# A change to a kernel

A Trainium2 kernel in raw Bass. Each change is traced through the code before it is run; then its result is given, and at the end why.

## The inputs

From the reference program:

~~~python
D_MODEL = 1024
BATCH = 1
SEQ = 1024
DEPTH = 1
DEC_BATCH = 8
DEC_SEQ = 4
PAST_LEN = 4096
PAGE_SIZE = 128
LRU_WIDTH = 768
LRU_BLOCKS = 12
LRU_BLOCK = LRU_WIDTH // LRU_BLOCKS
CONV_W = 4
RG_C = 8.0
SSM_WIDTH = 512
SSM_GROUP = 16
SSM_GROUPS = SSM_WIDTH // SSM_GROUP
SSM_STATE = 64
ATTN_HEADS = 12
HEAD_DIM = 64
ATTN_WIDTH = ATTN_HEADS * HEAD_DIM
DILATED_GROUPS = ((128, 1), (512, 4), (2048, 16))
W_MAX = max(w for w, _ in DILATED_GROUPS)
Q_BLOCK = 128
N_BRANCH = 3
D_FF = 4 * D_MODEL
IN_COLS = LRU_WIDTH + SSM_WIDTH + 3 * ATTN_WIDTH + N_BRANCH * D_MODEL
SPLITS = (LRU_WIDTH, LRU_WIDTH + SSM_WIDTH, LRU_WIDTH + SSM_WIDTH + ATTN_WIDTH,
          LRU_WIDTH + SSM_WIDTH + 2 * ATTN_WIDTH, LRU_WIDTH + SSM_WIDTH + 3 * ATTN_WIDTH)
RMS_EPS = 1e-6
NEG_INF = -1e30
kernel_name = 'hybrid_rglru_s5_dilated_attn_decode_step'
~~~

The reference program's inputs, by name, type and shape:

~~~text
x_prompt: float32 [1, 1024, 1024]
x_sample: float32 [8, 4, 1024]
state_conv: float32 [1, 8, 3, 768]
state_lru: float32 [1, 8, 768]
state_ssm_re: float32 [1, 8, 32, 64]
state_ssm_im: float32 [1, 8, 32, 64]
cache_k: float32 [1, 8, 2048, 12, 64]
cache_v: float32 [1, 8, 2048, 12, 64]
norm_pre_mix: float32 [1, 1024]
norm_post_mix: float32 [1, 1024]
norm_pre_mlp: float32 [1, 1024]
norm_post_mlp: float32 [1, 1024]
w_in: float32 [1, 1024, 6656]
conv_w: float32 [1, 4, 768]
conv_b: float32 [1, 768]
lru_wr: float32 [1, 12, 64, 64]
lru_br: float32 [1, 12, 64]
lru_wi: float32 [1, 12, 64, 64]
lru_bi: float32 [1, 12, 64]
lru_lambda: float32 [1, 768]
ssm_lambda_re: float32 [1, 32, 64]
ssm_lambda_im: float32 [1, 32, 64]
ssm_log_dt: float32 [1, 32]
ssm_b_re: float32 [1, 32, 64, 16]
ssm_b_im: float32 [1, 32, 64, 16]
ssm_c_re: float32 [1, 32, 16, 64]
ssm_c_im: float32 [1, 32, 16, 64]
ssm_d: float32 [1, 32, 16]
glu_w: float32 [1, 512, 1024]
glu_b: float32 [1, 1024]
w_proj_a: float32 [1, 768, 1024]
w_proj_b: float32 [1, 512, 1024]
w_proj_c: float32 [1, 768, 1024]
w_out: float32 [1, 1024, 1024]
mlp_w1: float32 [1, 1024, 4096]
mlp_w2: float32 [1, 4096, 1024]
~~~

## The kernel

This version passes the check below. Parts that the changes do not touch are left out, as marked.

~~~python
from contextlib import ExitStack
import numpy as np
import concourse.bass as bass
from concourse import mybir
F32 = mybir.dt.float32
F32R = mybir.dt.float32r
ALU = mybir.AluOpType
ACT = mybir.ActivationFunctionType
P = 128
D = 1024
KD = D // P
T = 1024
NB, TS = 8, 4
NS = NB * TS
N = T + NS
# ... lines 16 to 18 left out
HP = HEADS // 2
# ... lines 20 to 40 left out
FCH = 4
# ... lines 42 to 53 left out
UPS = list(range(2, NCH))
SUPER = [1, 2, 3, 0]
T_NAMES = ["11", "t1", "t2", "22", "t3", "21", "t4"]
UP_ORDER = [("11", "11"), ("s1", "t1"), ("s2", "t2"), ("s3", "t3"), ("s4", "22"), ("12", "21"), ("22", "t4")]
DOWN_ORDER = [("11", "11"), ("s2", "t2"), ("s3", "t3"), ("22", "t4"), ("s1", "t1"), ("s4", "22"), ("12", "21")]
NP = len(T_NAMES)
E_DOWN = NP * len(UPS)
E_ALL = E_DOWN + 2 * NP * len(SUPER)
SPARE = E_ALL - 1
HALF, QUART = N // 2, N // 4
# ... lines 64 to 87 left out
QUADS, ROUNDS = NB // 4, HP * NB // 4
# ... lines 89 to 95 left out
for _r in range(ROUNDS):
# ... lines 97 to 101 left out
SIDE.setdefault(S_TICK + S_STEP * (ROUNDS - 2) + 3, []).append(("pair_load", 0))
SIDE.setdefault(S_TICK + S_STEP * (ROUNDS - 1) + 3, []).append(("bias_load", 0))
# ... lines 104 to 146 left out
        self.eng, self.sem, self.n, self.base = eng, sem, 0, 0
# ... lines 148 to 166 left out
class Resumed:
    def __init__(self, sem, left):
        self.sem, self.left = sem, left
def past(eng, r, n):
    if n > 0:
        eng.wait_ge(r.sem, r.left + n)
def hybrid_layer(nc, t):
    v, s, pe = nc.vector, nc.scalar, nc.tensor
    with ExitStack() as ctx:
# ... lines 176 to 225 left out
        QB, KH = 4096, FCH * HALF * 4
# ... lines 227 to 235 left out
        q_b = [{"11": w_raw[:, 0], "22": w_raw[:, 1], "12": quad("B", 0, "q12"), "21": quad("B", QB, "q21"),
                "s1": quad("B", 2 * QB, "q_s1"), "s2": quad("B", 3 * QB, "q_s2")},
               {"11": quad("B", 8 * ROW, "r11"), "21": quad("B", 8 * ROW + QB, "r21"), "22": quad("B", 8 * ROW + 2 * QB, "r22"),
                "s1": quad("B", 8 * ROW + 3 * QB, "r_s1"), "s2": quad("B", 12 * ROW, "r_s2"), "12": quad("B", 12 * ROW + QB, "r12")}]
# ... lines 240 to 244 left out
        def slot(e):
            return spare if e == SPARE else slots[e % 3]
        def sum_of(name):
            return {"s3": "21", "s4": "s1"}.get(name, name)
        def up_source(g, name):
            return q22_odd if name == "22" and g % 2 else q_b[0][sum_of(name)]
        def down_source(u, name):
            return q_b[u][{"s3": "21", "s4": "s2"}.get(name, name)]
# ... lines 253 to 374 left out
        class NormSems:
            def __init__(self, name, tiles):
# ... lines 377 to 382 left out
                if name in ("n_in", "n_pre"):
                    self.hi = sem(name + "_hi")
                    self.lo = sem(name + "_lo")
# ... lines 386 to 402 left out
            sem("at_" + x) for x in ("s", "max", "p", "den", "pn", "t", "even", "odd", "pv", "o"))
        yo_out = sems("yo_out", 2)
        qk_in, vn_in, tab_in = sem("qk_in"), sem("vn_in"), sem("tab_in")
        k_in, v_in = sems("k_in", 2), sems("v_in", 2)
        sa_zero, sa_q, sa_vt, sa_vn, sa_s, sa_masked, sa_nb, sa_p, sa_t, sa_pt, sa_pv, sa_norm, sa_ot, sa_o = (
            sem("sa_" + x) for x in ("zero", "q", "vt", "vn", "s", "masked", "nb", "p", "t", "pt", "pv", "norm", "ot", "o"))
        yos_out = sem("yos_out")
        op_in = sems("op_in", 2)
        glu_in = sem("glu_in")
        op_h, op_l = sem("op_h"), sem("op_l")
        glu_y = sem("glu_y")
        glu_h, glu_l = sem("glu_h"), sem("glu_l")
        gate_in = sems("gate_in", 2)
        merged = sem("merged")
        o_hi, o_lo = sem("o_hi"), sem("o_lo")
        x2_out = sems("x2_out", KD)
        x2_done, x2_in, y_done, y_out = (sem(x) for x in ("x2_done", "x2_in", "y_done", "y_out"))
        go = sem("go")
        last_mm, last_kept, last_rows, y_own = sem("last_mm"), sem("last_kept"), sem("last_rows"), sem("y_own")
        hid_z, hid_f, hid_r = (sem("hid_" + x) for x in ("z", "f", "r"))
        c_last = sem("c_last")
        o_half, out_mm, out_kept = sem("o_half"), sem("out_mm"), sem("out_kept")
        quad_in = [dict(zip(("11", "12", "21", "22"), x)) for x in (
            (Resumed(s0_in, 16), Resumed(bias_in, 16), Resumed(st_out, 32), Resumed(yos_out, 16)),
            (Resumed(qk_in, 32), Resumed(vn_in, 16), Resumed(tab_in, 128), Resumed(s5_par_in, 48)))]
        xq_in, j_in = Resumed(us_in, 16 * 2 * TS), Resumed(lru_in[0], 80 * (T_XA // 2))
        t_raw_in = [Resumed(x, 16 * (S5_N // 2)) for x in ug_in]
# ... lines 430 to 435 stand in the diff
        x_high, x_low = Resumed(d5, 2), Resumed(a5, 4)
        t_high, t_low = Resumed(sa_nb, ROUNDS), Resumed(sa_p, ROUNDS)
        rows_dead, combined = Resumed(sa_masked, ROUNDS), Resumed(sa_t, ROUNDS)
        JOB = len(UPS)
        X_OPS = ["11", "22", "t1", "t2", "t3", "21", "t4"]
        def scratch_rows(x):
            x = x.rearrange("r n -> (r n)")
            return (x[0:P * G * C].rearrange("(x g n) -> x g n", x=P, g=G),
                    x[P * G * C:].rearrange("(r n) -> r n", n=NS))
        u_rows, u_new = scratch_rows(t["u_d"])
        y_rows, y_new = scratch_rows(t["y5_d"])
        def by_group(x):
            return x.rearrange("(t c) g n -> c t g n", c=GC)
        def u_stored(n):
            return 16 * (U_DMAS * min(n, T_U // 2) + max(n - T_U // 2, 0))
        block = ctx.enter_context(nc.Block())
        @block.sync
        def _(sy):
            def weights(i):
                for b in range(2):
                    wait(sy, w_split[b], i)
                    src = t["w"].rearrange("(i b) p k -> i b p k", b=2)
                    src = src[i, b] if isinstance(i, int) else src[bass.ds(i, 1), b].rearrange("a p k -> p (a k)")
                    sy.dma_start(w_raw[:, b], src).then_inc(w_loaded[b], 16)
            def weight_pairs(first, last):
                with sy.Fori(first, last) as i:
                    weights(i)
# ... lines 463 to 533 left out
            def sp_step(name, n):
# ... lines 535 to 573 left out
                elif name == "k_load" and n + 2 < ROUNDS:
                    k_units(n + 2)
                elif name == "v_load":
                    sy.wait_ge(sa_pv, n + 1)
                    for u in range(4 * n + V_RING, min(4 * n + V_RING + 4, 4 * ROUNDS)):
                        v_unit(u)
                elif name == "pair_load":
                    sy.wait_ge(sa_s, ROUNDS - 1)
                    at_load(0)
                elif name == "bias_load":
                    sy.wait_ge(sa_s, ROUNDS)
# ... lines 585 to 611 left out
            sy.wait_ge(sa_o, ROUNDS)
# ... lines 613 to 658 left out
            def row_free(q, k):
                sy.wait_ge(x2_out[k], 16 * (q + 1))
                sy.wait_ge(n_pre.lo, q * KD + k + 1)
# ... lines 662 to 683 left out
            def plain_store(n):
                sy.wait_ge(hid_f, n + 1)
                c, low, k = n // FCH, n % FCH < 2, n // FCH * N + n % 2 * HALF
                for half in range(2):
                    to = hp_d[c][:, n % 2 * HALF:(n % 2 + 1) * HALF] if low and half else h_d[T_NAMES.index(
                        "11" if low else "2" + str(half + 1))][:, k:k + HALF]
# ... lines 690 to 697 left out
            def down_quad(n, u, name):
                c = (int(name[0]) - 1) * FCH * P + (int(name[1]) - 1) * 2 * P
                to = q_b[u][name].rearrange("p (t c k) -> p t c k", t=2, c=2)
# ... lines 701 to 725 left out
            def t_load(j):
                n = NP * SUPER[j // NP] + T_NAMES.index(DOWN_ORDER[j % NP][1])
# ... lines 728 to 737 left out
            for g in range(len(UPS)):
                if g == 0:
                    past(sy, x_low, NP)
                else:
                    past(sy, w_low, NP * g)
# ... lines 743 to 746 left out
                past(sy, w_sum, 4 * g + 3)
                next_quad(g + 1, "11")
                past(sy, w_low, NP * g + 4)
                next_quad(g + 1, "21")
                past(sy, w_low, NP * g + 6)
                next_quad(g + 1, "12")
                if g == JOB - 1:
                    past(sy, entry, E_DOWN - 3)
# ... lines 755 to 757 left out
                for name in MADE_A[0:2 if g == JOB - 1 else 3]:
                    t_store(g, name)
            past(sy, entry, E_DOWN - 1)
            for name in ("11", "21", "22"):
                down_quad(0, 1, name)
            for name in ("11",) + MADE_B:
                t_store(JOB - 1, name)
            past(sy, entry, E_DOWN)
            down_quad(0, 1, "12")
            def job_load(c):
                past(sy, h_out, 32 * STD)
                if c:
                    past(sy, t_out[1], 16 * (4 * JOB + 4 * c))
                else:
                    stored_t(JOB)
                for name in ("22", "12", "11", "21"):
                    src = hp_d[c] if name == "12" else h_d[T_NAMES.index(name)][:, c * N:(c + 1) * N]
                    sy.dma_start(j_t[name], src).then_inc(j_in.sem, 16)
            def job_store(c):
                for n, (name, at) in enumerate((("t3", "22"), ("t1", "12"), ("t2", "11"), ("t4", "21"))):
                    past(sy, t_made, 4 * (JOB + c) + n + 1)
                    sy.dma_start(h_d[T_NAMES.index(name)][:, c * N:(c + 1) * N], j_t[at]).then_inc(t_out[1].sem, 16)
            def nothing():
                pass
            JOBS = {NP: lambda: job_load(0), NP + 4: lambda: job_store(0), NP + 6: lambda: job_load(1), 2 * NP + 3: lambda: job_store(1)}
            for n in range(len(SUPER)):
                for i in range(NP):
                    j = NP * n + i
                    if j + 2 < NP * len(SUPER):
                        if (j + 2) % NP == 0:
                            m = (j + 2) // NP
                            if m + 1 < len(SUPER):
                                stored_t(2 * (m + 1))
                            else:
                                past(sy, t_out[1], 16 * (4 * JOB + 8))
                        t_load(j + 2)
                    JOBS.get(j, nothing)()
                    if n + 1 < len(SUPER):
                        w0, l0 = 4 * len(UPS) + 8 * n, E_DOWN + 2 * NP * n
                        for u in range(2):
                            if i == 2:
# ... lines 799 to 815 stand in the diff
                for k in range(KD):
                    if own_row(q, k):
                        sy.wait_ge(y_own, OWN_ROWS.index(k) + 1)
                    else:
                        sy.wait_ge(y_done, rows_added(q, k + 1))
                    sy.dma_start(t["y"][:, k, last_piece(q)], res_rows[k][:, last_piece(q)]).then_inc(y_out, 16)
            sy.wait_ge(y_out, 16 * KD * LAST_P)
        @block.gpsimd
        def _(pool):
            pool.memset(zeros[:], 0.0).then_inc(w_zero, 1)
            pool.wait_ge(w_zero, 1)
            def low_of(i, b):
                pool.wait_ge(w_half, 2 * i + b + 1)
                pool.tensor_tensor(w_lo[:, b].rearrange("p k m -> p (k m)"), w_raw[:, b],
                                   w_hi[:, b].rearrange("p k m -> p (k m)").bitcast(F32), ALU.subtract).then_inc(w_split[b], 1)
            def split(i, b, used, skip=0, to=None):
                pool.wait_ge(*used)
                pool.wait_ge(w_loaded[b], 16 * (i + 1))
                hi, lo = (w.rearrange("p k m -> p (k m)") for w in (to or (w_hi[:, b], w_lo[:, b])))
                pool.tensor_tensor(hi.rearrange("p (a m) -> p a m", a=2), w_raw[:, b].rearrange("p (a m) -> p a m", a=2), zeros[:].unsqueeze(1).broadcast_to([P, 2, KD * P // 2]), ALU.add).then_inc(w_half, 1)
                pool.wait_ge(w_half, 2 * i + (b + 1 - skip))
                pool.tensor_tensor(lo, w_raw[:, b], hi.bitcast(F32), ALU.subtract).then_inc(w_split[b], 1)
            def pair(i, before, uses, skip=0):
                for b in range(2):
                    split(i, b, (mm_ready[b], uses + 1) if before == SINGLE else (mm_ready[1], uses + (1 + b)), skip)
            def run(first, last):
                kind, u0 = PAIRS[first - 1], USES[first - 1]
                assert all(k == kind for k in PAIRS[first - 1:last - 1])
                if last - first == 1:
                    pair(first, kind, u0)
                else:
                    with pool.Fori(first, last) as i:
# ... lines 848 to 863 left out
            for n in range(KD):
                pool.wait_ge(o_half, n + 1)
                pool.tensor_tensor(out_w[n][1][:].rearrange("p k m -> p (k m)"), w_raw[:, n % 2],
                                   out_w[n][0][:].rearrange("p k m -> p (k m)").bitcast(F32), ALU.subtract).then_inc(w_split[n % 2], 1)
            for n in range(4):
                hi, lo = first_w[n]
                pool.wait_ge(o_half, KD + n + 1)
                pool.tensor_tensor(lo[:].rearrange("p k m -> p (k m)"), w_raw[:, n % 2],
                                   hi[:].rearrange("p k m -> p (k m)").bitcast(F32), ALU.subtract).then_inc(w_split[n % 2], 1)
# ... lines 873 to 875 left out
            def low(e, src):
                hi, lo = (w.rearrange("p k m -> p (k m)") for w in slot(e))
                past(pool, w_high, e + 1)
                pool.tensor_tensor(lo, src, hi.bitcast(F32), ALU.subtract).then_inc(w_low.sem, 1)
            def total(to, a, b, op):
                pool.tensor_tensor(to, a, b, op).then_inc(w_sum.sem, 1)
            for g in range(len(UPS)):
                q = dict(q_b[0])
                q["22"] = up_source(g, "22")
                e, n = NP * g, 4 * g
                low(e, q["11"])
                past(pool, quad_in[g % 2]["22"], 16 * (g // 2 + 1))
                past(pool, quad_in[0]["21"], 16 * (g + 1))
                past(pool, w_low, e - NP + 5)
                total(q["s1"], q["21"], q["22"], ALU.add)
                past(pool, w_sum, n + 1)
                total(q["s2"], q["s1"], q["11"], ALU.subtract)
                low(e + 1, q["s1"])
                past(pool, w_sum, n + 2)
                total(q["21"], q["11"], q["21"], ALU.subtract)
                low(e + 2, q["s2"])
                past(pool, quad_in[0]["12"], 16 * (g + 1))
                past(pool, w_low, e + 2)
                total(q["s1"], q["12"], q["s2"], ALU.subtract)
                past(pool, w_sum, n + 4)
                low(e + 3, q["21"])
                low(e + 4, q["s1"])
                low(e + 5, q["12"])
                low(e + 6, q["22"])
            def quads_in(eng, n, u, name):
                seen = 0
                if u == 0:
                    seen = 16 * (len(UPS) // 2 if name == "22" else len(UPS))
                elif name == "22":
                    seen = 16 * (len(UPS) // 2)
                past(eng, quad_in[u][name], seen + 32 * (n + 1))
            for n in range(len(SUPER)):
# ... lines 913 to 922 stand in the diff
                        past(pool, entry, E_DOWN)
# ... lines 924 to 941 stand in the diff
                    if not own_row(q, k):
                        n = rows_added(q, k)
                        pool.wait_ge(last_rows, n + 1)
                        y = res_rows[k][:, last_piece(q)]
                        pool.tensor_tensor(y, y, ff_tmp[n % 4], ALU.add).then_inc(y_done, 1)
        @block.scalar
        def _(act):
            step = Steps(act, act_own)
            def squares(n, src, ready):
                for k in range(KD):
                    ready(k)
                    wait(act, n.added, k - 1)
                    s.activation(n.t.sq[:, k % 2], src[:, k], ACT.Square).then_inc(n.sq, 1)
            def root(n):
                act.wait_ge(n.sum, 1)
                s.activation(blocks(n.t.rs[:]), pset(0), ACT.Sqrt, bias=EPS, scale=1.0 / D).then_inc(n.rs, 1)
            def high_parts(n):
                for k in range(KD):
                    act.wait_ge(n.h, k + 1)
                    s.activation(op_hi[:, k], n.t.tmp[:, k % 2], ACT.Copy).then_inc(n.hi, 1)
            def weight_high(i, b):
                act.wait_ge(w_loaded[b], 16 * (i + 1))
                s.activation(w_hi[:, b].rearrange("p k m -> p (k m)"), w_raw[:, b], ACT.Copy).then_inc(w_half, 1)
            squares(n_in, acc, lambda k: act.wait_ge(x_in[k], 16))
            for b in range(2):
                weight_high(0, b)
            root(n_in)
# ... lines 969 to 977 left out
            def stage_free(i, b, last):
                act.wait_ge(mm_ready[b], i + 1)
                wait(act, stored[b], last)
# ... lines 981 to 1170 left out
            def mlp_high(q, k):
                act.wait_ge(x2_done, q * KD + k + 1)
                s.activation(mop_hi[:, k, piece(q)], res_p[:, k], ACT.Copy, scale=gains[:, 2, k:k + 1]).then_inc(n_pre.hi, 1)
# ... lines 1174 to 1184 left out
                        for k in AFTER[pos]:
                            mlp_high(q - 1, k)
                            pre_square(q - 1, k)
                    if q == 2 and pos == 3:
                        pre_root(0)
                    if q == 2 and pos in UP_HIGH:
                        up_high(UP_HIGH.index(pos))
            mix_root(2)
            for k in range(KD):
                if k == 2:
                    pre_root(1)
                mlp_high(2, k)
            for k in range(2):
                pre_square(2, k)
            def first_relu(b):
                act.wait_ge(mm_ready[b], USES[P_MLP] + 1)
                s.activation(blocks(relu_t[:, b]), pset(b), ACT.Relu).then_inc(hid_r, 1)
                act.wait_ge(hid_r, b + 1)
                act.sem_inc(mm_free[b], 1)
            def unit(n, src):
                act.wait_ge(hid_z, n + 1)
                past(act, h_out, 32 * n)
                s.activation(stage[:, 1], src, ACT.Square).then_inc(hid_f, 1)
            def x_high_part(name, src):
                n = X_OPS.index(name)
                past(act, x_made, {"11": 1, "22": 2, "21": 4, "t3": 5, "t1": 6, "t2": 7, "t4": 8}[name])
                s.activation(up_op[name][0][:].rearrange("p k n -> p (k n)"), xq[src][:].rearrange("p k n -> p (k n)"),
# ... lines 1212 to 1218 stand in the diff
                    g, name = e // NP, UP_ORDER[e % NP][0]
                    src = up_source(g, name)
                    if name[0] == "s":
                        past(act, w_sum, 4 * g + {"s1": 1, "s2": 2, "s3": 3, "s4": 4}[name])
                    else:
                        past(act, quad_in[g % 2 if name == "22" else 0][name], 16 * ((g // 2 if name == "22" else g) + 1))
                else:
                    n, i, u = (e - E_DOWN) // (2 * NP), (e - E_DOWN) // 2 % NP, e % 2
                    name = DOWN_ORDER[i][0]
                    src = down_source(u, name)
                    if name[0] == "s":
                        past(act, w_sum, 4 * len(UPS) + 8 * n + {"s1": 1 + 2 * u, "s2": 2 + 2 * u, "s3": 5 + u, "s4": 7 + u}[name])
                    else:
                        seen = 16 * (len(UPS) // 2 if name == "22" else (0 if u else len(UPS)))
                        past(act, quad_in[u][name], seen + 32 * (n + 1))
                s.activation(slot(e)[0].rearrange("p k m -> p (k m)"), src, ACT.Copy).then_inc(w_high.sem, 1)
            def t_high_part(j):
                past(act, t_raw_in[j % 2], 16 * (j // 2 + 1))
                past(act, entry, E_DOWN + 2 * (j - 1) if j >= 2 else E_DOWN - NP + 2 + j)
                s.activation(down_op[j % 2][0][:].rearrange("p k n -> p (k n)"), t_raw[j % 2][:].rearrange("p k n -> p (k n)"),
                             ACT.Copy).then_inc(t_high.sem, 1)
            def keep(g, name, x):
                if name == "11":
                    past(act, t_out[0], 16 * 3 * (g - 1))
                    past(act, t_out[1], 16 * 4 * (g - 1))
                else:
                    past(act, t_out[0], 16 * 3 * g)
# ... lines 1246 to 1261 left out
            act.wait_ge(n_pre.lo, KD * NBLK)
# ... lines 1263 to 1284 left out
            for e in range(E_ALL):
                past(act, entry, e + 1 if e < E_ALL - 2 * 2 else 0)
                if e < E_DOWN:
# ... lines 1288 to 1290 left out
                ahead = E_DOWN - 3 <= e < E_DOWN
                if e + 3 < E_ALL and not ahead:
# ... lines 1293 to 1296 left out
                if e < E_DOWN:
# ... lines 1298 to 1301 left out
                if e in (E_DOWN - 3, E_DOWN - 2):
                    t_high_part(e - E_DOWN + 3)
                if e >= E_DOWN and e % 2 and (e - E_DOWN) // 2 + 2 < NP * len(SUPER):
                    t_high_part((e - E_DOWN) // 2 + 2)
# ... lines 1306 to 1316 left out
            past(act, t_out[1], 16 * (4 * JOB + 8))
# ... lines 1318 to 1324 left out
        def _(dve):
# ... lines 1326 to 1343 left out
            def normed_parts(n, src, gain):
                for k in range(KD + 1):
                    if k < KD:
                        wait(dve, n.lo, k - 1)
                        v.scalar_tensor_tensor(out=n.t.tmp[:, k % 2], in0=src[:, k], scalar=gains[:, gain, k:k + 1],
                                               in1=n.t.rstd[:], op0=ALU.mult, op1=ALU.mult).then_inc(n.h, 1)
                    if k:
                        dve.wait_ge(n.hi, k)
                        v.tensor_tensor(op_lo[:, k - 1], n.t.tmp[:, (k - 1) % 2], op_hi[:, k - 1].bitcast(F32),
                                        ALU.subtract).then_inc(n.lo, 1)
# ... lines 1354 to 1381 left out
            def cmul(o, a, b, t1, t2, conj=False, negate_im=False):
                tt(t1, a[0], b[0], ALU.mult)
                tt(t2, a[1], b[1], ALU.mult)
                tt(o[0], t1, t2, ALU.add if conj else ALU.subtract)
                tt(t1, a[0], b[1], ALU.mult)
                tt(t2, a[1], b[0], ALU.mult)
                if negate_im:
                    step(v.scalar_tensor_tensor(out=o[1], in0=t1, scalar=-1.0, in1=t2, op0=ALU.mult, op1=ALU.subtract))
                else:
                    tt(o[1], t1, t2, ALU.subtract if conj else ALU.add)
# ... lines 1392 to 1412 left out
            ts(tiny(8), tiny(8), ROUND, ALU.subtract)
# ... lines 1414 to 1461 left out
            tt(tiny(17), tiny(17), tiny(18), ALU.subtract)
# ... lines 1463 to 1496 left out
            def s5_states(c):
# ... lines 1498 to 1513 left out
                tt(z[1], u1, u2, ALU.subtract)
# ... lines 1515 to 1567 left out
            def sample_work(name, r):
# ... lines 1569 to 1589 left out
                elif name == "values":
# ... lines 1591 to 1593 left out
                    v.tensor_scalar(so[:], ps[:, 6, 0:P], mxs[:, 3:4], None, ALU.mult).then_inc(sa_norm, 1)
# ... lines 1595 to 1652 left out
            for k in range(K_B):
                dve.wait_ge(op_h, k + 1)
                hi, lo = op_hi[:, k].bitcast(F32), op_lo[:, k]
                v.tensor_tensor(lo[:, 0:T].rearrange("p (k t) -> p t k", t=L), glu_src[k][:, 0:T].rearrange("p (t k) -> p t k", t=L),
                                hi[:, 0:T].rearrange("p (k t) -> p t k", t=L), ALU.subtract)
                v.tensor_tensor(lo[:, T:N].rearrange("p (b t) -> p t b", t=TS), glu_src[k][:, T:N].rearrange("p (t b) -> p t b", t=TS),
                                hi[:, T:N].rearrange("p (b t) -> p t b", t=TS), ALU.subtract).then_inc(op_l, 1)
            for n in range(K_B):
# ... lines 1661 to 1668 left out
                v.tensor_tensor(op_lo[:, K_B + n], prod_t[:, 1], op_hi[:, K_B + n].bitcast(F32), ALU.subtract).then_inc(glu_l, 1)
            def low_part(dst_hi, dst_lo, first, k):
                dve.wait_ge(op_h, first + k + 1)
                v.tensor_tensor(dst_lo[:, k], stage[:, k % 2], dst_hi[:, k].bitcast(F32), ALU.subtract).then_inc(op_l, 1)
# ... lines 1673 to 1696 left out
            def out_low_part(k):
                dve.wait_ge(o_hi, k + 1)
                v.tensor_tensor(hid_lo[:, k], acc[:, k], hid_hi[:, k].bitcast(F32), ALU.subtract).then_inc(o_lo, 1)
# ... lines 1700 to 1709 left out
            def last_low(q):
                dve.wait_ge(o_hi, KD + q)
                dve.wait_ge(merged, 3 * KD + q)
                v.tensor_tensor(hid_lo[:, KD - 1, piece(q)], acc[:, KD - 1, piece(q)], hid_hi[:, KD - 1, piece(q)].bitcast(F32),
                                ALU.subtract).then_inc(o_lo, 1)
# ... lines 1715 to 1748 left out
            def mlp_low(q, k):
                x = q * KD + k
                dve.wait_ge(n_pre.hi, x + 1)
                v.scalar_tensor_tensor(out=mop_lo[:, k, piece(q)], in0=res_p[:, k], scalar=gains[:, 2, k:k + 1],
                                       in1=mop_hi[:, k, piece(q)].bitcast(F32), op0=ALU.mult,
                                       op1=ALU.subtract).then_inc(n_pre.lo, 1)
# ... lines 1755 to 1818 left out
            def x_low_part(name, src):
                past(dve, x_high, X_OPS.index(name) + 1)
                hi, lo = up_op[name]
                v.tensor_tensor(flat(lo), flat(xq[src]), flat(hi).bitcast(F32), ALU.subtract).then_inc(x_low.sem, 1)
# ... lines 1823 to 1827 left out
            std_unit(2)
            x_norm("12")
            x_norm("21")
            x_low_part("11", "11")
            dve.wait_ge(mm_ready[0], USES[P_MLP] + 2)
            x_low_part("22", "22")
            x_sum("22", "22", "12", ALU.subtract, 4)
            std_unit(3)
            x_sum("12", "12", "11", ALU.subtract, 5)
            x_low_part("t1", "12")
            std_unit(4)
            x_sum("11", "22", "11", ALU.add, 6)
            x_low_part("t2", "11")
            x_sum("12", "21", "11", ALU.subtract, 7)
            for n in range(5, STD):
                std_unit(n)
            for name, src in (("t3", "22"), ("21", "21"), ("t4", "12")):
                x_low_part(name, src)
            def t_low_part(j):
                past(dve, t_high, j + 1)
                hi, lo = down_op[j % 2]
                v.tensor_tensor(flat(lo), flat(t_raw[j % 2]), flat(hi).bitcast(F32), ALU.subtract).then_inc(t_low.sem, 1)
            def ps_add(e, g, to, other):
                past(dve, entry, e + 1)
                past(dve, kept_act, 2 * g + 2)
                v.tensor_tensor(four(to), four(other), banks(e % 2), ALU.add).then_inc(kept_dve.sem, 1)
                past(dve, kept_dve, 5 * g + e % NP - 1)
            def t_part(n, to, a, b, op):
# ... lines 1856 to 1861 stand in the diff
                past(dve, t_out[1], 16 * 4 * g)
                ps_add(e + 2, g, o12, o11)
                ps_add(e + 3, g, o21, o12)
                tt(o12, o12, o22, ALU.add)
                v.tensor_tensor(o22, o22, o21, ALU.add).then_inc(y22_made.sem, 1)
                ps_add(e + 4, g, o12, o12)
                ps_add(e + 5, g, o11, o11)
# ... lines 1869 to 1882 stand in the diff
                past(dve, j_in, 16 * 4 * (c + 1))
                n = 4 * (JOB + c)
                t_part(n + 1, j_t["22"], j_t["22"], j_t["12"], ALU.subtract)
                t_part(n + 2, j_t["12"], j_t["12"], j_t["11"], ALU.subtract)
                t_part(n + 3, j_t["11"], j_t["22"], j_t["11"], ALU.add)
                t_part(n + 4, j_t["21"], j_t["21"], j_t["11"], ALU.subtract)
            def in_pieces(x, u):
                return x[:, 2 * u:2 * u + 2].rearrange("p m (z n) -> p m z n", z=2)
            def combine(to, a):
                v.tensor_tensor(flat(sums[to]), flat(sums[to]), flat(sums[a]), ALU.add).then_inc(combined.sem, 1)
            K0 = 5 * len(UPS)
            ALL_TO = [(6, 5, 3, 2), (5, 3, 2), (3, 2), (3,), (5, 2), (5,), (6,)]
            COMBINE = [(), ((1, 0),), ((2, 1),), ((3, 2),), ((1, 4), (2, 4)), ((5, 1),), ((6, 0),)]
            for n in range(len(SUPER)):
                last = n == len(SUPER) - 1
                for i in range(NP - 2 if last else NP):
                    j = NP * n + i
                    if n == 0 and i == 4:
                        past(dve, t_out[0], 16 * 3 * JOB)
                        past(dve, t_out[1], 16 * 4 * JOB)
                    for u in range(2):
                        past(dve, entry, E_DOWN + 2 * j + u + 1)
                        got = banks(u).rearrange("p (m z) n -> p m z n", m=2)
                        if n == 0:
                            v.tensor_copy(in_pieces(sums[i], u), got).then_inc(kept_dve.sem, 1)
                        else:
                            past(dve, kept_dve, K0 + 2 * (j - (1 if last else NP)) + u + 1)
                            for x in ALL_TO[i] if last else (i,):
# ... lines 1911 to 1916 stand in the diff
                        job(j // NP - 1)
                    if n == len(SUPER) - 2:
                        past(dve, kept_dve, K0 + 2 * j + 2)
                        for to, a in COMBINE[i]:
                            combine(to, a)
                            past(dve, combined, sum(len(x) for x in COMBINE[:i]) + 1 + COMBINE[i].index((to, a)))
            def last_sum(q, n):
                i, x = NP - 2 + q // 2, 4 * q + n
                dve.wait_ge(last_mm, x + 1)
                past(dve, kept_dve, LAST_KEPT)
                to = sums[i][:, n, q % 2 * QUART:(q % 2 + 1) * QUART]
                v.tensor_tensor(to, to, ps[:, x % LAST_BANKS, 0:LAST_B], ALU.add).then_inc(last_kept, 1)
            def add_last(q, x):
                n = KD * q + x
                dve.wait_ge(n_ff.sq, n + 1)
                wait(dve, n_ff.added, n)
                if x == 0:
                    v.tensor_copy(sum_ps, ff_sq[x % 4]).then_inc(n_ff.added, 1)
                else:
                    v.tensor_tensor(sum_ps if x < KD - 1 else pre_rstd[:, last_piece(q)], sum_ps, ff_sq[x % 4], ALU.add).then_inc(n_ff.added, 1)
            def last_inverse(q):
                dve.wait_ge(n_ff.rs, q + 1)
                wait(dve, last_rows, KD * q)
                v.reciprocal(rstd_ps, ff_rs).then_inc(n_ff.h, 1)
                dve.wait_ge(n_ff.h, q + 1)
            def last_row(q, k):
                n = rows_added(q, k)
                src = last_acc(q, k)
                dve.wait_ge(last_kept, 4 * q + 4)
                if own_row(q, k):
                    to, y = own_ps, res_rows[k][:, last_piece(q)]
                    step(v.scalar_tensor_tensor(out=to, in0=src, scalar=gains[:, 3, k:k + 1], in1=rstd_ps, op0=ALU.mult, op1=ALU.mult))
                    v.tensor_tensor(y, y, to, ALU.add).then_inc(y_own, 1)
                    dve.wait_ge(y_own, OWN_ROWS.index(k) + 1)
                else:
# ... lines 1952 to 1958 stand in the diff
                    add_last(q, x)
                rows = list(range(KD)) if q else []
                for n in range(2):
                    last_sum(q, n)
                for x in (4, 5):
                    add_last(q, x)
                if q:
                    last_inverse(q - 1)
                for k in rows[0:3]:
                    last_row(q - 1, k)
                for n in range(2, 4):
                    last_sum(q, n)
                for x in (6, 7):
                    add_last(q, x)
                for k in rows[3:]:
                    last_row(q - 1, k)
            last_inverse(LAST_P - 1)
            for k in range(KD):
                last_row(LAST_P - 1, k)
        @block.tensor
        def _(te):
            def product(i, b, kts, dst, w0, hi, lo, ready, uses, tick=None):
                wait(te, w_split[b], i + 1)
                wait(te, mm_free[dst], uses)
                for n, k in enumerate(kts):
                    ready(k)
                    for part, (w, x) in enumerate(((w_hi, hi), (w_hi, lo), (w_lo, hi))):
                        for q in range(NBLK):
# ... lines 1987 to 1994 left out
            def product_pair(tiles, kts, hi, lo, ready, uses):
# ... lines 1996 to 1998 left out
                for n, k in enumerate(kts):
                    ready(k)
                    for i, b, dst, w0 in tiles:
                        for part, (w, x) in enumerate(((w_hi, hi), (w_hi, lo), (w_lo, hi))):
# ... lines 2003 to 2015 left out
            product_pair([(0, b, b, 0) for b in range(2)], range(KD), op_hi, op_lo, lambda k: te.wait_ge(n_in.lo, k + 1), 0)
# ... lines 2017 to 2080 left out
            def sample_turn(r):
                te.wait_ge(sa_norm, r + 1)
# ... lines 2083 to 2117 left out
            def banks_free(step):
                n = PE_STEPS.index(step)
                if n:
                    name, m = PE_STEPS[n - 1]
                    te.wait_ge(*{"turn": (s5_wtt, m + 1), "taps": (s5_kpad, m + 1), "states": (s5_v_read, m + 1), "out": (s5_y, m + 1),
                                 "gate_r": (lru_sig, 5 * m + 1), "gate_s": (lru_sig, 5 * m + 3), "gate_i": (lru_sig, 5 * m + 5),
                                 "v_turn": (sa_vn, 1), "scores": (sa_masked, m + 1), "p_turn": (sa_pt, m + 1),
                                 "values": (sa_norm, m + 1), "o_turn": (sa_o, m + 1)}[name])
# ... lines 2126 to 2144 left out
            te.wait_ge(sa_o, ROUNDS)
# ... lines 2146 to 2218 left out
            def projection(first, kts, hi, lo, ready):
                u0 = USES[first]
                for b in range(2):
                    product(first, b, kts, b, 0, hi, lo, ready, u0)
                with te.Fori(1, KD // 2) as i:
                    for b in range(2):
                        product(i + first, b, kts, b, 0, hi, lo, nothing, i + u0)
            projection(P_A, range(K_A), hid_hi, hid_lo, lambda k: te.wait_ge(op_l, K_B + k + 1))
            projection(P_C, range(K_C), op_hi, op_lo, lambda k: te.wait_ge(op_l, K_B + K_A + k + 1))
            def out_tile(q, pos):
# ... lines 2229 to 2235 left out
                hi, lo = out_w[n]
                for k in range(KD):
# ... lines 2238 to 2241 left out
                    for part, (w, y) in enumerate(((hi, hid_hi), (hi, hid_lo), (lo, hid_hi))):
# ... lines 2243 to 2267 left out
            for q in range(NBLK - 1):
                te.wait_ge(n_pre.lo, KD * (q + 1))
# ... lines 2270 to 2280 left out
            for k in range(KD):
                te.wait_ge(n_pre.lo, KD * (NBLK - 1) + k + 1)
# ... lines 2283 to 2286 left out
            for b in range(2):
                te.wait_ge(w_split[b], P_MLP + 2)
                te.wait_ge(mm_free[b], USES[P_MLP] + 1)
                hi, lo = up_w[b]
                for k in range(KD):
                    for part, (w, y) in enumerate(((hi, mop_hi), (hi, mop_lo), (lo, mop_hi))):
# ... lines 2293 to 2316 left out
            def last_tile(e, op, q, n):
                (w_h, w_l), x = slot(e), 4 * q + n
# ... lines 2319 to 2327 left out
                mm.then_inc(last_mm, 1)
            def strassen(e, op, bank):
                w_h, w_l = slot(e)
                for k in range(FCH):
                    for m in range(2):
                        for part, (w, y) in enumerate(((w_h, op[0]), (w_h, op[1]), (w_l, op[0]))):
                            for z in range(2):
                                mm = pe.matmul(ps[:, 4 * bank + 2 * m + z, 0:QUART], w[:, FCH * m + k], y[:, k, z * QUART:(z + 1) * QUART],
                                               start=(k == 0 and part == 0), stop=(k == FCH - 1 and part == 2))
                return mm
            for g in range(len(UPS)):
                for i, (_, name) in enumerate(UP_ORDER):
                    e = NP * g + i
                    past(te, w_low, e + 1)
                    if g == 0:
                        past(te, x_low, X_OPS.index(name) + 1)
                    if e < 2:
                        te.wait_ge(mm_free[e], USES[P_MLP] + FCH)
                    elif (e - 2) % NP < 2:
                        past(te, kept_act, 2 * ((e - 2) // NP) + (e - 2) % NP + 1)
                    else:
                        past(te, kept_dve, 5 * ((e - 2) // NP) + (e - 2) % NP - 1)
                    strassen(e, up_op[name], e % 2).then_inc(entry.sem, 1)
            for n in range(len(SUPER)):
                for i in range(NP):
                    j = NP * n + i
                    past(te, t_low, j + 1)
                    if n == len(SUPER) - 1 and i >= NP - 2:
# ... lines 2356 to 2362 stand in the diff
                                        last_total(q - 1)
                    else:
                        for u in range(2):
                            e = E_DOWN + 2 * j + u
                            past(te, w_low, e + 1)
                            past(te, kept_dve, 5 * len(UPS) + 2 * (j - 1) + u + 1)
                            strassen(e, down_op[j % 2], u).then_inc(entry.sem, 1)
            last_total(LAST_P - 1)
def _features(a):
    n = a.shape[-1] // P
    return a.reshape(-1, n, P).transpose(2, 1, 0)
def _tiles(w):
    k, m = w.shape
    return w.reshape(k // P, P, m // P, P).transpose(2, 1, 0, 3)
def _doubled(tiles, first, second):
    return np.concatenate([tiles[first], tiles[second]], axis=2)
def _log_count(delta):
    count = sum(((delta >= 0) & (delta <= w) & (delta % d == 0)).astype(np.int64) for w, d in GROUPS)
    return np.where(count > 0, np.log(np.maximum(count, 1)) / SCALE, MASKED).astype(np.float32)
def kernel(**inputs):
    import concourse.bacc as bacc
    from concourse.bass_utils import run_bass_kernel_spmd
    a = {k: np.asarray(x)[0] if k not in ("x_prompt", "x_sample") else np.asarray(x) for k, x in inputs.items()}
    w_in = _tiles(a["w_in"])
    xa, u = slice(0, T_XA), slice(T_XA, T_XA + T_U)
    rest = slice(T_XA + T_U, None)
    glu, pb = _tiles(a["glu_w"]), _tiles(a["w_proj_b"])
    pad = np.zeros((KD, P, KD - K_A, P), np.float32)
    w1, w2 = _tiles(a["mlp_w1"]), [_tiles(a["mlp_w2"][c * FCH * P:(c + 1) * FCH * P]) for c in range(NCH)]
    even, odd = slice(0, None, 2), slice(1, None, 2)
    up = [w1[c * FCH:(c + 1) * FCH] for c in range(NCH)]
    down = [_doubled(w, even, odd) for w in w2]
    mlp = [up[0]]
    for c in range(NCH - 1):
        mlp += [up[c + 1], down[c]]
    mlp.append(down[-1])
# ... lines 2399 to 2479 left out
~~~

## The check

Each version is built for the chip and then run in the instruction-level simulator with its race detector on. The run must end, and the outputs must be finite and agree with the reference within bounds. A version can fail by a data race, a semaphore race, a deadlock, NaN or inf, wrong values, a read of memory that it has not written, or a refusal by the build. The simulator fills memory that was never written with NaN and refuses most reads of bytes that still belong to an earlier tile.

## Change 1, to the kernel above

~~~diff
--- before.py
+++ after.py
@@ -430,6 +430,7 @@
         h_out = Resumed(toep_in[0], 16 * L * (S5_N // 2))
         t_out = [Resumed(toep_in[1], 16 * L * (S5_N // 2)), Resumed(const_in, 80)]
         w_sum, w_high, w_low = Resumed(sa_zero, 1), Resumed(sa_q, 1), Resumed(sa_vt, 1)
+        w_low_two = Resumed(sa_norm, ROUNDS)
         entry, kept_act, kept_dve = Resumed(sa_vn, 1), Resumed(us_zero, 1), Resumed(lam_e, 1)
         t_made, x_made = Resumed(lam_a, 1), Resumed(d5p, 1)
         squared, y22_made = Resumed(sa_pt, ROUNDS), Resumed(sa_ot, ROUNDS)
@@ -799,17 +800,17 @@
                                 past(sy, w_sum, w0 + 5 + u)
                                 down_quad(n + 1, u, "11")
                             if i == 3:
-                                past(sy, w_low, l0 + 2 * 2 + u + 1)
+                                past(sy, w_low_two, l0 + 2 * 2 + u + 1 - E_DOWN)
                                 down_quad(n + 1, u, "21")
                             if i == 5:
-                                past(sy, w_low, l0 + 2 * 3 + u + 1)
+                                past(sy, w_low_two, l0 + 2 * 3 + u + 1 - E_DOWN)
                                 down_quad(n + 1, u, "22")
                             if i == 6:
-                                past(sy, w_low, l0 + 2 * 6 + u + 1)
+                                past(sy, w_low_two, l0 + 2 * 6 + u + 1 - E_DOWN)
                                 down_quad(n + 1, u, "12")
                     elif i == NP - 1:
                         past(sy, t_low, NP * len(SUPER))
-                        past(sy, w_low, E_ALL - 3)
+                        past(sy, w_low_two, E_ALL - 3 - E_DOWN)
                         for k in range(KD):
                             sy.dma_start(res_rows[k][:], t["x2_d"][:, k]).then_inc(x2_in, 16)
             for q in range(LAST_P):
@@ -913,10 +914,12 @@
                 e, c = E_DOWN + 2 * NP * n, 4 * len(UPS) + 8 * n
                 for u in range(2):
                     q = q_b[u]
-                    low(e + u, q["11"])
-                    quads_in(pool, n, u, "21")
-                    quads_in(pool, n, u, "22")
-                    past(pool, w_low, e - 2 + u if n else 0)
+                    for name in ("21", "22", "11"):
+                        quads_in(pool, n, u, name)
+                    if n:
+                        past(pool, w_low_two, e - 2 + u - E_DOWN)
+                    else:
+                        past(pool, w_low, E_DOWN)
                     total(q["s1"], q["21"], q["22"], ALU.add)
                     past(pool, w_sum, c + 2 * u + 1)
                     if n == 0 and u == 1:
@@ -924,18 +927,12 @@
                     total(q["s2"], q["s1"], q["11"], ALU.subtract)
                 past(pool, w_sum, c + 4)
                 for u in range(2):
-                    low(e + 2 + u, q_b[u]["s2"])
+                    past(pool, w_low_two, e + u + 1 - E_DOWN)
                     total(q_b[u]["21"], q_b[u]["11"], q_b[u]["21"], ALU.subtract)
-                past(pool, w_sum, c + 6)
                 for u in range(2):
-                    low(e + 4 + u, q_b[u]["21"])
                     quads_in(pool, n, u, "12")
-                    past(pool, w_low, e + 2 + u + 1)
+                    past(pool, w_low_two, e + 2 + u + 1 - E_DOWN)
                     total(q_b[u]["s2"], q_b[u]["12"], q_b[u]["s2"], ALU.subtract)
-                past(pool, w_sum, c + 8)
-                for i in range(3, NP):
-                    for u in range(2):
-                        low(e + 2 * i + u, down_source(u, DOWN_ORDER[i][0]))
             pool.wait_ge(x2_in, 16 * KD)
             for q in range(LAST_P):
                 for k in range(KD):
@@ -1212,7 +1209,7 @@
                              ACT.Copy).then_inc(x_high.sem, 1)
             def entry_high(e):
                 if e == SPARE:
-                    past(act, w_low, E_ALL - 2 * NP + 2 * 2 + 2)
+                    past(act, w_low_two, E_ALL - 2 * NP + 2 * 2 + 2 - E_DOWN)
                 elif e >= 3:
                     past(act, entry, e - 2)
                 if e < E_DOWN:
@@ -1856,6 +1853,11 @@
                 v.tensor_tensor(to, a, b, op).then_inc(t_made.sem, 1)
                 past(dve, t_made, n)
             past(dve, x_low, NP)
+            def low(e):
+                n, i, u = (e - E_DOWN) // (2 * NP), (e - E_DOWN) // 2 % NP, e % 2
+                hi, lo = (w.rearrange("p k m -> p (k m)") for w in slot(e))
+                past(dve, w_high, e + 1)
+                v.tensor_tensor(lo, down_source(u, DOWN_ORDER[i][0]), hi.bitcast(F32), ALU.subtract).then_inc(w_low_two.sem, 1)
             for g in range(len(UPS)):
                 e, m, o11 = NP * g, 4 * g, o_11[g % 2]
                 o12, o21, o22 = (o_t[x] for x in ("12", "21", "22"))
@@ -1869,14 +1871,18 @@
                 past(dve, squared, m + 2)
                 past(dve, t_out[0], 16 * 3 * g)
                 t_part(m + 1, o_t["t3"], o22, o12, ALU.subtract)
+                if g == JOB - 1:
+                    low(E_DOWN)
                 ps_add(e + 6, g, o21, o21)
                 if g == JOB - 1:
                     t_low_part(0)
+                    low(E_DOWN + 1)
                 past(dve, squared, m + 3)
                 t_part(m + 2, o12, o12, o11, ALU.subtract)
                 t_part(m + 3, o_t["t2"], o_t["t3"], o11, ALU.add)
                 if g == JOB - 1:
                     t_low_part(1)
+                    low(E_DOWN + 2)
                 past(dve, squared, m + 4)
                 t_part(m + 4, o_t["t4"], o21, o_t["t2"], ALU.subtract)
             def job(c):
@@ -1911,6 +1917,10 @@
                                 to = in_pieces(sums[x], u)
                                 mm = v.tensor_tensor(to, to, got, ALU.add)
                             mm.then_inc(kept_dve.sem, 1)
+                        if E_DOWN + 2 * j + u + 3 < E_ALL:
+                            low(E_DOWN + 2 * j + u + 3)
+                    if last and i == NP - 3:
+                        low(E_ALL - 1)
                     if j + 2 < NP * len(SUPER):
                         t_low_part(j + 2)
                     if j in (NP + 2, 2 * NP + 1):
@@ -1952,7 +1962,7 @@
                     wait(dve, y_done, n - 3)
                     v.scalar_tensor_tensor(out=ff_tmp[n % 4], in0=src, scalar=gains[:, 3, k:k + 1],
                                            in1=rstd_ps, op0=ALU.mult, op1=ALU.mult).then_inc(last_rows, 1)
-            past(dve, w_low, E_ALL - 2)
+            past(dve, w_low_two, E_ALL - 2 - E_DOWN)
             dve.wait_ge(x2_in, 16 * KD)
             for q in range(LAST_P):
                 for x in range(4):
@@ -2356,7 +2366,7 @@
                         for z in range(2):
                             q = 2 * (i - NP + 2) + z
                             for u in range(2):
-                                past(te, w_low, E_DOWN + 2 * j + u + 1)
+                                past(te, w_low_two, E_DOWN + 2 * j + u + 1 - E_DOWN)
                                 for m in range(2):
                                     last_tile(E_DOWN + 2 * j + u, down_op[j % 2], q, 2 * u + m)
                                     if q and (u, m) == (1, 0):
~~~

### Trace

1. Hunks in the diff's order.
 - 430: adds `w_low_two = Resumed(sa_norm, ROUNDS)`, a second counter beside `w_low` (`sa_vt`).
 - 799: the sync waits before refilling quads 21, 22 and 12, and before the `res_rows` load, move to `w_low_two` minus `E_DOWN`.
 - 913 and 924: Pool loses every `low` of the down phase. Its waits for the quads and for the low parts are regrouped, and the waits on `w_sum` at c+6 and c+8 go.
 - 1212: the ScalarE wait for the SPARE slot moves.
 - 1856: adds a DVE `low(e)` that writes the slot's low half and increments `w_low_two`.
 - 1869: DVE calls `low(E_DOWN)`, `low(E_DOWN + 1)` and `low(E_DOWN + 2)` in the last up job.
 - 1911: DVE calls `low` three entries ahead in the down loop, and `low(E_ALL - 1)` near the end.
 - 1952: the DVE tail wait moves.
 - 2356: the TensorE wait in the `last_tile` branch moves.

2. Numbers. D_FF = 4096 and FCH * P = 512 give NCH = 8, so UPS has 6 entries and JOB = 6. NP = 7, so E_DOWN = 42, E_ALL = 42 + 2*7*4 = 98 and SPARE = 97. In the up phase Pool runs `low(e)` to `low(e + 6)` for six values of g, which is 42 increments of `w_low.sem`.

3. Is `sa_norm` free for reuse? Its earlier increments come from `v.tensor_scalar(so[:], ...).then_inc(sa_norm, 1)` in "values", once per round, on DVE. The new increments also come from DVE, after those in program order, and the base is ROUNDS. Earlier waits such as `te.wait_ge(sa_norm, r + 1)` need at most ROUNDS. The printed lines show no other user, so no wait is ambiguous here.

4. Is the new low part of entry 42 ordered against the old contents of its slot? Slot 42 % 3 = 0 was last used by entry 39. ScalarE runs `past(act, entry, e - 2)`, which is entry >= 40, so the product of entry 39 has finished. It then increments `w_high`. DVE waits `past(dve, w_high, e + 1)` = 43 before writing `lo`, so it inherits that order. Entry 44 likewise follows product 41 through entry >= 42. Closed by the `w_high` wait.

5. Does DVE read the sums without waiting on `w_sum`? For entry 44 (n = 0, i = 1, u = 0, name s2), ScalarE waits `w_sum` 24 + 2, reads the buffer and increments `w_high`. DVE reads only after `w_high` 45. The Pool sum is therefore ordered before the DVE read.

6. Pool overwrites at n = 0. The sum into q_b[0]["s1"] waits `past(pool, w_low, E_DOWN)` = 42, which Pool's own up phase reaches. The sum into "21" reads values protected by `past(pool, w_sum, c + 4)`, and waits `w_low_two` 1 and 2. The second sum into "s2" waits for 3 and 4, which are the low parts of entries 44 and 45, the readers of the first s2. ScalarE's reads come before those through `w_high`. The removed c+6 wait guarded Pool's own read of "21" inside `low`. That read now sits on DVE behind ScalarE's wait for s3 at c + 5 + u.

7. Pool at n = 1: e = 56, and the wait is 56 - 2 + u - 42 = 12 + u. The last reader of the s2 buffer in n = 0 is name s4 (i = 5), entries 52 and 53, which give counts 11 and 12. The wait covers both. The sync refill of "21" waits 5 + u, the low part of the s3 entries 46 and 47. Those counts agree with the offset.

8. DVE down-loop coverage: entries 42 to 44 come from the last up job. For j and u the call takes 42 + 2j + u + 3, so it starts at 45. The loop covers j = 0 to 25, since the last n stops at i = 4, and its largest argument is 42 + 50 + 1 + 3 = 96. Entry 97 is the extra call `low(E_ALL - 1)`. All 56 entries have one DVE low part, in order, if the loop proceeds.

9. Does every consumer of a down-phase low part use the new counter? Changed consumers are sync, Pool, the SPARE wait, the DVE tail and TensorE's `last_tile` branch. The TensorE loop has a second branch for all other products, printed and outside the changed lines of the hunk:
 `e = E_DOWN + 2 * j + u`
 `past(te, w_low, e + 1)`
 `past(te, kept_dve, 5 * len(UPS) + 2 * (j - 1) + u + 1)`
 `strassen(e, down_op[j % 2], u).then_inc(entry.sem, 1)`
 For n = 0, i = 0, u = 0 this waits for `sa_vt` at 1 + 43 = 44.

10. Can `w_low` still reach 43? It is `Resumed(sa_vt, 1)`. Its only increment after the resume is in Pool's `low`, and after the hunks at 913 and 924 that function is called only in the `for g in range(len(UPS))` loop, 42 times. The final value is 1 + 42 = 43, against 44 needed. DVE's `low` increments `w_low_two.sem`, which is `sa_norm`. The base 1 marks the sample phase's use of `sa_vt` as complete, and the same base served the exact up-phase counts. Nothing supplies the missing increment.

11. Consequences by hand. TensorE never issues the product of entry 42, so `entry` stays at 42. DVE at n = 0, i = 0, u = 0 waits `past(dve, entry, E_DOWN + 2 * j + u + 1)` = 43 and stops before `low(45)`. ScalarE's `entry_high(45)` waits entry >= 43 and stops. Pool at n = 0 waits `w_low_two` 4, for entry 45, and stops. Sync waits on sums and low parts from those engines. No path leads back to an increment of `sa_vt`.

12. Could another fault come earlier? The added DVE calls in the last up job wait on `w_high` 43 to 45. Part of ScalarE's loop near E_DOWN - 3 (1293 to 1301) is left out, so whether an extra cycle sits there is not decided. Such a cycle would also be a hang. The early accesses in steps 4 to 6 are ordered and their waits have one meaning.

13. Weighing: the one certain fault is the TensorE wait left on `w_low`, met at the first down product on every schedule. The new reads and writes before it close through `w_high`. The forecast is that the run stops there with TensorE waiting on `sa_vt` one short, and the other engines behind it.

Verdict before the run: it deadlocks (chance of passing: 2 in 100).

### Result

The version deadlocked.

~~~text
DeadlockException: Deadlock detected!
simulate(): machine quiescent with 18 timeline(s) still parked — deadlock:
  core 0 I-1216: parked on SemWait { wait: SyncWait { sync_type: semaphore, id: 210, ant_name: Some("sa_p"), wait_mode: sem_ge_imm, wait_value: Some(15), wait_reg: None }, receive_overhead_ns: 0 }
  core 0 I-18342: parked on SemWait { wait: SyncWait { sync_type: semaphore, id: 205, ant_name: Some("sa_vt"), wait_mode: sem_ge_imm, wait_value: Some(44), wait_reg: None }, receive_overhead_ns: 12 }
  core 0 I-1882: parked on SemWait { wait: SyncWait { sync_type: semaphore, id: 214, ant_name: Some("sa_norm"), wait_mode: sem_ge_imm, wait_value: Some(16), wait_reg: None }, receive_overhead_ns: 35 }
  core 0 I-3803: parked on SemWait { wait: SyncWait { sync_type: semaphore, id: 206, ant_name: Some("sa_vn"), wait_mode: sem_ge_imm, wait_value: Some(44), wait_reg: None }, receive_overhead_ns: 4 }
  core 0 I-6901: parked on SemWait { wait: SyncWait { sync_type: semaphore, id: 206, ant_name: Some("sa_vn"), wait_mode: sem_ge_imm, wait_value: Some(44), wait_reg: None }, receive_overhead_ns: 7 }
[cut]
~~~

## Trying a fix

Steps 9 to 11 found this fault: the general down branch of TensorE keeps `past(te, w_low, e + 1)`, hence the parked wait for 44 on `sa_vt`, which ends at 43. The waits for 44 on `sa_vn` and 16 on `sa_norm` follow from it. Only this wait needs the new counter.

~~~diff
--- before.py
+++ after.py
@@ -2375,5 +2375,5 @@
                         for u in range(2):
                             e = E_DOWN + 2 * j + u
-                            past(te, w_low, e + 1)
+                            past(te, w_low_two, e + 1 - E_DOWN)
                             past(te, kept_dve, 5 * len(UPS) + 2 * (j - 1) + u + 1)
                             strassen(e, down_op[j % 2], u).then_inc(entry.sem, 1)
~~~

For entry 42 TensorE now waits for one DVE low part, already made in the last up job, and each later product waits for its own. DVE stays three entries ahead, and each slot is reused only after its earlier product, through `entry` and `w_high`. The risk is a second fault in the down phase that the stop hid, above all around left-out loads or the SPARE slot; the printed counts agree, so passing is likely. Chance of passing: 84 in 100.

The patched version passed the check.

The pass confirms the cause: with one wait moved to `w_low_two`, the down phase ran to its end, and no second fault showed in this run. The patch cures the fault and gives up no part of the change. The printed code shows no other place to mend. The patched version was not run on a chip.

## Why change 1 failed

The rule comes from the code: a wait for a count needs enough increments on its own semaphore, so when a producer's increments move to another semaphore, each wait on the old one that needs them to reach its count has to move along or go. Before the change Pool's own down-phase `low` calls incremented `w_low` and so met TensorE's wait. A chip would hang as well, as the unsatisfiable semaphore waits on the Trainium skill's page "Debugging Trainium Hangs" describe; not run.

The trace in hindsight. The forecast before the run was right, by the real cause; steps 9 and 10 decided it. Step 11 misplaces one stop: ScalarE's loop waits for `entry` 43 at its head for e = 42, and the guard `e + 3 < E_ALL and not ahead` places `entry_high(45)`, whose own wait has the same target, after that; the call itself stands in left-out lines. Step 6 gives the wait at c + 4 a wrong role: the sum into "21" reads the loaded quads 11 and 21, whose arrival `quads_in` waits for, and the waits at c + 1 and c + 3 already put its overwrite of "21" after the sums into "s1", which read the old contents. Step 12 left open a cycle in the left-out part of ScalarE's loop near `E_DOWN - 3`. The message settles that: TensorE had reached the wait for entry 42's low part, so all up products were issued, and Pool's wait for the fourth low part comes after its wait for the third, so DVE was past `low(E_DOWN + 2)`. The later accesses of steps 7 and 8 were not reached in the failing run; the patched version ran them in the simulator.

To carry over. When increments leave a semaphore, list every wait on it, including those in unchanged branches, and compare each target with the increments that remain.
